# A change to a kernel

A Trainium2 kernel in Tile. Each change is traced through the code before it is run; then its result is given, and at the end why.

## The inputs

From the reference program:

~~~python
D_MODEL = 1024
BATCH = 1
SEQ = 2048
DEPTH = 1
DEC_BATCH = 1
DEC_SEQ = 256
PAST_LEN = 128
HEAD_DIM = D_MODEL // 16
N_HEADS = 8
N_KV_HEADS = 2
GQA_GROUP = N_HEADS // N_KV_HEADS
WINDOW = 128
BLOCK = 128
N_FOURIER_GROUPS = 4
FOURIER_GROUP_WIDTH = D_MODEL // 16
N_MEM = 256
N_MEM_HEADS = 4
ATTN_WIDTH = N_HEADS * HEAD_DIM
KV_WIDTH = N_KV_HEADS * HEAD_DIM
FOURIER_WIDTH = N_FOURIER_GROUPS * FOURIER_GROUP_WIDTH
MEM_WIDTH = N_MEM_HEADS * HEAD_DIM
MIX_WIDTH = ATTN_WIDTH + FOURIER_WIDTH + MEM_WIDTH
IN_WIDTH = ATTN_WIDTH + 2 * KV_WIDTH + FOURIER_WIDTH + MEM_WIDTH
D_FF = 4 * D_MODEL
EPS = 1e-6
NEG_INF = -1e30
kernel_name = "hymba_style_window_gqa_fnet_memory_encoder"
_drawn_inputs = setup_inputs
def setup_inputs(seed: int = 0) -> dict:
    key = jax.random.key(seed)
    ks = jax.random.split(key, 16)
    f32 = jnp.float32
    def gain(k, shape):
        return 1.0 + 0.02 * jax.random.normal(k, shape, f32)
    return {
        'x_prompt': jax.random.normal(ks[0], (BATCH, SEQ, D_MODEL), f32),
        'x_sample': jax.random.normal(ks[1], (DEC_BATCH, DEC_SEQ, D_MODEL), f32),
        'mem_prompt': jax.random.normal(ks[2], (BATCH, N_MEM, D_MODEL), f32),
        'mem_sample': jax.random.normal(ks[3], (DEC_BATCH, N_MEM, D_MODEL), f32),
        'g_mix': gain(ks[4], (DEPTH, D_MODEL)),
        'w_in': jax.random.normal(ks[5], (DEPTH, D_MODEL, IN_WIDTH), f32) * D_MODEL ** -0.5,
        'g_mem': gain(ks[6], (DEPTH, D_MODEL)),
        'w_mem_kv': jax.random.normal(ks[7], (DEPTH, D_MODEL, 2 * MEM_WIDTH), f32) * D_MODEL ** -0.5,
        'sinks': 0.5 * jax.random.normal(ks[8], (DEPTH, N_HEADS), f32),
        'g_grp': gain(ks[9], (DEPTH, MIX_WIDTH)),
        'w_out': jax.random.normal(ks[10], (DEPTH, MIX_WIDTH, D_MODEL), f32) * MIX_WIDTH ** -0.5,
        'g_ffn': gain(ks[11], (DEPTH, D_MODEL)),
        'w_ff1': jax.random.normal(ks[12], (DEPTH, D_MODEL, D_FF), f32) * D_MODEL ** -0.5,
        'w_ff2': jax.random.normal(ks[13], (DEPTH, D_FF, D_MODEL), f32) * D_FF ** -0.5,
        'g_final': gain(ks[14], (D_MODEL,)),
    }
def setup_inputs(seed=0):
    import zlib
    import numpy as np
    out = dict(_drawn_inputs(seed))
    spreads = {}
    factors = {'g_mix': 2.911,
     'g_mem': 4.924,
     'sinks': 36.392,
     'g_grp': 3.672,
     'g_ffn': 3.72,
     'g_final': 8.228}
    for name, (base, spread) in spreads.items():
        noise = np.random.default_rng([zlib.crc32(name.encode()), seed]).standard_normal(out[name].shape)
        drawn = base * np.exp(spread * noise) if base else spread * noise
        out[name] = __import__('jax').numpy.asarray(drawn.astype(out[name].dtype))
    for name, factor in factors.items():
        out[name] = (out[name] * factor).astype(out[name].dtype)
    return out
~~~

## The kernel

This version passes the check below. Parts that the changes do not touch are left out, as marked.

~~~python
from contextlib import ExitStack
import numpy as np
import concourse.bass as bass
import concourse.tile as tile
from concourse import mybir
from concourse._compat import with_exitstack
F32 = mybir.dt.float32
F32R = mybir.dt.float32r
BF16 = mybir.dt.bfloat16
AF = mybir.ActivationFunctionType
ALU = mybir.AluOpType
AX = mybir.AxisListType
PSUM = bass.MemoryType.PSUM
DRAM = bass.MemoryType.DRAM
P = 128
D = 1024
KT = D // P
S0, S1 = 2048, 256
T = S0 + S1
NB0, NB1 = S0 // P, S1 // P
NBLK = NB0 + NB1
NH, NMH, HD = 8, 4, 64
NQ = NH + NMH
INW = 1280
# ... lines 25 to 27 left out
BIG = 1e30
CH = 768
NCH = T // CH
CT = CH // P
# ... lines 32 to 38 left out
def _tables():
    ident = np.eye(P, dtype=np.float32)
# ... lines 41 to 44 left out
    bias = np.where(dist[:, None, :] <= P, slopes[None, :, None] * dist[:, None, :], np.float32(BIG))
    bias = np.ascontiguousarray(bias.astype(np.float32))
# ... lines 47 to 69 left out
def _channel_order():
    lo, mid, hi = [], [], []
# ... lines 72 to 80 left out
def trunk(ctx, tc, x, mem, w_in, w_mem, w_out, w1, w2, g_mix, g_mem, g_grp, g_ffn,
          g_final, sinks, ident_d, bias_d, cdft_d, seq_d, flip_d, y):
    nc = tc.nc
    pe, act, dve, pool, sp = nc.tensor, nc.scalar, nc.vector, nc.gpsimd, nc.sync
    def mm(out, lhsT, rhs, start, stop):
        pe.matmul(out, lhsT, rhs, start=start, stop=stop)
    def hi_of(out, src, scale=1.0):
        act.activation(out, src, AF.Copy, scale=scale)
    def lo_of(out, src, hi, eng=None):
        (eng or dve).tensor_tensor(out=out, in0=src, in1=hi.bitcast(F32), op=ALU.subtract)
    cpool = ctx.enter_context(tc.tile_pool(name="consts", bufs=1))
    dpool = ctx.enter_context(tc.tile_pool(name="scratch", bufs=1, space=DRAM))
    ident = cpool.tile([P, P], F32, name="ident")
# ... lines 94 to 96 left out
    Qd = dpool.tile([NBLK, P, NQ, P], F32R, name="Qd")
    Kd = dpool.tile([P, 2, 2, T], F32R, name="Kd")
    Vd = dpool.tile([NBLK, P, 2, 2, HD], F32R, name="Vd")
    Kmd = dpool.tile([2, P, NMH, 2, 2 * P], F32R, name="Kmd")
    Vmd = dpool.tile([2, P, 2, NMH, 2, HD], F32R, name="Vmd")
    Yd0 = dpool.tile([S0, 2 * P], F32, name="Yd0")
    Yd1 = dpool.tile([S1, 2 * P], F32, name="Yd1")
    X2d = dpool.tile([T, D], F32, name="X2d")
# ... lines 105 to 116 stand in the diff
        def norm_transposed(src, gbc, name):
            xs = []
# ... lines 119 to 125 stand in the diff
                dve.scalar_tensor_tensor(out=xt, in0=xt, scalar=st, in1=gbc, op0=ALU.mult, op1=ALU.mult)
                xs.append(xt)
            hh, hl = [], []
            for kp in range(KT // 2):
                ps = pst.tile([P, 2, 2, P], F32, tag="t", name=f"tp_{name}_{kp}")
                for j in range(2):
                    for i in range(2):
                        k = 2 * kp + j
# ... lines 134 to 142 left out
        def proj_T(ps, wh, wl, hh, hl):
            for k in range(KT):
                mm(ps, wh(k), hh[k], k == 0, False)
                mm(ps, wh(k), hl[k], False, False)
                mm(ps, wl(k), hh[k], False, k == KT - 1)
        def proj_N(ps, wh, wl, hh, hl, i):
            t = slice(i * P, (i + 1) * P)
            for k in range(KT):
                mm(ps, hh[k][:, t], wh(k), k == 0, False)
                mm(ps, hh[k][:, t], wl(k), False, False)
                mm(ps, hl[k][:, t], wh(k), False, k == KT - 1)
# ... lines 154 to 156 left out
        for kq in range(2):
            wm.append([fpool.tile([P, 4, 512], F32R, tag="F8", bufs=5, name=f"wm{c}_{kq}") for c in "hl"])
# ... lines 159 to 173 left out
        for r in range(2):
            if r == 1:
                memT.append(norm_transposed(mem[256:512, :], gmem, "m1"))
            hh, hl = memT[r]
# ... lines 178 to 192 left out
            psv = ps.rearrange("p i (h d) -> p i h d", h=NMH)
# ... lines 194 to 196 left out
        for k in range(KT):
            wh = apool.tile([P, INW], F32R, name=f"winh_{k}")
            wl = apool.tile([P, INW], F32R, name=f"winl_{k}")
            for a, b in ((0, 640), (640, 1280)):
                s = stage4k(f"wins_{k}_{a}")
                sp.dma_start(s[:, 0:b - a], w_in[k * P:(k + 1) * P, a:b])
                hi_of(wh[:, a:b], s[:, 0:b - a])
                lo_of(wl[:, a:b], s[:, 0:b - a], wh[:, a:b])
# ... lines 205 to 226 stand in the diff
                    pg = psg.tile([P, 2, 2, P], F32, tag="g", name=f"pg_{g}")
                    for i in range(2):
                        for m in range(2):
                            t = slice(i * P, (i + 1) * P)
# ... lines 231 to 238 stand in the diff
                    lo_of(kt[:, 1], ps[:, 0], kt[:, 0])
                    for dup in range(2):
                        for kv in range(2):
# ... lines 242 to 248 stand in the diff
                                 vt.rearrange("p b v l d -> p b (v l d)").bitcast(F32))
                else:
                    q = apool.tile([P, 2, 2, 2, P], F32R, tag="Qs", bufs=2, name=f"q_{g}_{mp}")
                    qv = q.rearrange("p b j e t -> p e j b t")
                    pv = ps.rearrange("p j (b t) -> p j b t", b=2)
                    for e in range(2):
                        a = slice(e * HD, (e + 1) * HD)
                        o = slice((1 - e) * HD, (2 - e) * HD)
                        for j in range(2):
                            act.activation(qv[a, e, j], pv[a, j], AF.Copy, scale=-0.125)
                            dve.scalar_tensor_tensor(out=qv[o, e, j], in0=pv[a, j], scalar=-0.125,
                                                     in1=qv[a, e, j].bitcast(F32), op0=ALU.mult, op1=ALU.subtract)
                    h0 = {0: 0, 1: 4, 4: 8}[mp]
                    sp.dma_start(Qd[2 * g:2 * g + 2, :, h0:h0 + 4].rearrange("b p h t -> p b (h t)").bitcast(F32),
                                 q.rearrange("p b j e t -> p b (j e t)").bitcast(F32))
        for g in range(8):
            group(g)
        flip = fpool.tile([P, P], F32, name="flip")
# ... lines 267 to 277 stand in the diff
            seq = fpool.tile([P, 2, 2, P], F32R, tag="seq", bufs=2, name=f"seq_{ti}")
            pool.dma_start(seq, seq_d[ti])
            Mh = fpool.tile([P, 2, 2, P], F32R, tag="Mh", bufs=2, name=f"Mh_{ti}")
            Ml = fpool.tile([P, 2, 2, P], F32R, tag="Ml", bufs=2, name=f"Ml_{ti}")
            po = psg.tile([P, 2, P], F32, tag="g", name=f"po_{ti}")
            if M2 is not None:
                M = M1
                hi_of(Mh, M)
# ... lines 286 to 297 left out
                        mm(po[:, :, cc], seq[:, c, l], mt[:, 0, :, cc], n == 0, n == 2)
            yr = fpool.tile([P, 256], F32, tag="yr", bufs=2, name=f"yr_{ti}")
            qs = fpool.tile([P, 2, 62], F32, tag="qs", bufs=1, name=f"qs_{ti}")
            act.activation(qs, po[:, :, 66:128], AF.Copy)
            sub(yr[:, 0:124].rearrange("p (m c) -> p m c", m=2), po[:, :, 0:62], qs)
            add(yr[:, 132:256].rearrange("p (m c) -> p m c", m=2), po[:, :, 0:62], qs)
            act.activation(yr[:, 124:132].rearrange("p (m c) -> p m c", m=2), po[:, :, 62:66], AF.Copy)
            st = fpool.tile([P, 1], F32, tag="fst", bufs=2, name=f"fst_{ti}")
# ... lines 306 to 330 stand in the diff
        fg = f8("ffg")
        for j in range(1, 4):
            sub(fg[:, j - 1], o[:, j], o[:, 8 - j])
            add(fg[:, j + 2], o[:, j], o[:, 8 - j])
        f = lambda j: fg[:, j - 1]
        gg = lambda j: fg[:, j + 2]
        a = lambda j: ab[:, j]
# ... lines 338 to 347 left out
        p_, q_, pi_, qi_, r_, s_, ri_, si_ = (w[:, i] for i in range(8))
# ... lines 349 to 358 left out
        A, B = slice(0, 66), slice(66, 128)
        def pair(t1, re, ni_pos, ni_neg):
# ... lines 361 to 383 left out
        bneg = fpool.tile([P, 2 * P], F32, name="bneg")
        dve.tensor_scalar(out=bneg, in0=b(2), scalar1=-1.0, scalar2=0.0, op0=ALU.mult, op1=ALU.add)
        pair(2, lin(v[:, 4], C2, b(0), PL), lin(v[:, 5], C2, b(2), PL), lin(v[:, 5], -C2, bneg, PL))
        pair(6, lin(v[:, 4], -C2, b(0), PL), lin(v[:, 5], C2, bneg, PL), lin(v[:, 5], -C2, b(2), PL))
        z1 = fpool.tile([P, 2, 2 * P], F32, tag="M", bufs=2, name="z1")
        add(z1[:, 0], X1[:, 0], X1[:, 1])
        sub(z1[:, 1], X1[:, 0], X1[:, 1])
# ... lines 391 to 434 stand in the diff
            sp.dma_start(km.bitcast(F32), Kmd[r].bitcast(F32))
# ... lines 436 to 559 stand in the diff
                try:
                    next(feed[0])
# ... lines 562 to 625 stand in the diff
            return xs
        def transpose_tile(XT, xs, c, i):
            for g in range(2):
                t = ps_t.tile([P, 4, P], F32, tag="t", name=f"tf_{c}_{i}_{g}")
                for j in range(4):
                    pe.transpose(t[:, j], xs[:, (4 * g + j) * P:(4 * g + j + 1) * P], ident)
                h = XT[0][:, 4 * g:4 * g + 4, i * P:(i + 1) * P]
                l = XT[1][:, 4 * g:4 * g + 4, i * P:(i + 1) * P]
                hi_of(h, t)
# ... lines 635 to 641 stand in the diff
                    yield from transpose_tile(XT, xs, c, i)
            return XT, gen()
        GF = 2
        def ffn1(c, XT, f):
# ... lines 646 to 652 stand in the diff
                ns = slice(n * half, (n + 1) * half)
                for k in range(KT):
                    mm(ps, hv[:, k], XT[0][:, k, ns], k == 0, False)
# ... lines 656 to 665 stand in the diff
            return (hh, hl) + w
        def ffn2(c, acc, j, parts, side):
            for i in range(CT):
                ts_ = slice(i * P, (i + 1) * P)
                for n in range(2):
                    ns = slice(n * 512, (n + 1) * 512)
                    ps = ps_y.tile([P, 512], F32, tag="y", name=f"y_{c}_{j}_{i}_{n}")
                    last = len(parts) - 1
                    for q, (hh, hl, wh, wl) in enumerate(parts):
                        mm(ps, hh[:, ts_], wh[:, ns], q == 0, False)
                        mm(ps, hh[:, ts_], wl[:, ns], False, False)
                        mm(ps, hl[:, ts_], wh[:, ns], False, q == last)
                    if j == 0:
                        dve.tensor_copy(acc[i][:, ns], ps)
                    else:
                        add(acc[i][:, ns], acc[i][:, ns], ps)
                    if side is not None:
                        next(side, None)
                if j == NF // GF - 1:
# ... lines 685 to 694 stand in the diff
            sp.dma_start(y[r0:r0 + P, :], at)
        XT, g = make_xt(0)
# ... lines 697 to 703 stand in the diff
                parts = [ffn1(c, XT, j * GF + q) for q in range(GF)]
                if j == NF // GF - 1 and c + 1 < NCH:
                    XTn, side = make_xt(c + 1)
                if prev is not None:
                    ffn2(c, acc, j - 1, prev, side)
                prev = parts
            ffn2(c, acc, NF // GF - 1, prev, side)
            if c + 1 < NCH:
# ... lines 712 to 717 stand in the diff
    v = {n: np.asarray(a) for n, a in inputs.items()}
    order = _channel_order()
    rows = np.concatenate([np.arange(512), 512 + order, np.arange(768, 1024)])
    ident, bias, cdft, seq = _tables()
    feeds = [
        ("x", np.concatenate([v["x_prompt"][0], v["x_sample"][0]], axis=0)),
        ("mem", np.concatenate([v["mem_prompt"][0], v["mem_sample"][0]], axis=0)),
# ... lines 725 to 743 left out
    for name, a in feeds:
        a = np.ascontiguousarray(a)
        arrays[f"in_{name}_dram"] = a
        args.append(nc.dram_tensor(f"in_{name}_dram", a.shape, mybir.dt.from_np(a.dtype), kind="ExternalInput").ap())
# ... lines 748 to 753 left out
~~~

## The check

Each version is built for the chip and then run in the instruction-level simulator with its race detector on. The run must end, and the outputs must be finite and agree with the reference within bounds. A version can fail by a data race, a semaphore race, a deadlock, NaN or inf, wrong values, a read of memory that it has not written, or a refusal by the build. The simulator fills memory that was never written with NaN and refuses most reads of bytes that still belong to an earlier tile. Tile gives a tile its slot at its first write; tiles of one tag take their slots in the order in which the code first writes them, while other ready work may be reordered; a deadlock over slots is found when the kernel is built. The race detector takes semaphore waits and drains, with what follows from them, as order. Queue order serves between TensorE's matmuls and transposes, except in the row-tile case below; on another engine it does not order a compute instruction's write after an earlier compute instruction's read, whatever the distance. It also counts as data races, when nothing orders them, two engines on one PSUM bank and 32-partition quadrant, reads included; two matmuls from different row tiles of one tiling mode into one bank and quadrant; and two Pool instructions in which different Q7 cores both read or both write the same 16 partitions, the cores being counted from each operand's start partition. A wait on an engine's compute instruction covers its earlier compute instructions. Most reads of SBUF or PSUM bytes last written under another tensor's name are refused, padding included.

## Change 1, to the kernel above

~~~diff
--- before.py
+++ after.py
@@ -105,12 +105,16 @@
     def rstd_of(st, width):
         pool.tensor_scalar(out=st, in0=st, scalar1=1.0 / width, scalar2=EPS, op0=ALU.mult, op1=ALU.add)
         pool.tensor_tensor(out=st, in0=st, in1=mhalf[:, 0:1], op=ALU.pow)
-    with ExitStack() as ph:
-        fpool = ph.enter_context(tc.tile_pool(name="four", bufs=1))
-        apool = ph.enter_context(tc.tile_pool(name="inproj", bufs=1))
-        pst = ph.enter_context(tc.tile_pool(name="ps_t", bufs=2, space=PSUM))
-        psm = ph.enter_context(tc.tile_pool(name="ps_m", bufs=4, space=PSUM))
-        psg = ph.enter_context(tc.tile_pool(name="ps_g", bufs=2, space=PSUM))
+    def region(stack, side, name, bufs=1, space=None):
+        kw = {} if space is None else {"space": space}
+        return stack.enter_context(tc.tile_pool(name=name, bufs=bufs, side=side, reuse_waits="tile", **kw))
+    left, right = ExitStack(), ExitStack()
+    if True:
+        fpool = region(left, "left", "four")
+        psg = region(left, "left", "ps_g", 2, PSUM)
+        apool = region(right, "right", "inproj")
+        pst = region(right, "right", "ps_t", 2, PSUM)
+        psm = region(right, "right", "ps_m", 4, PSUM)
         cdft = apool.tile([P, 2, P], F32R, name="cdft")
         def stage4k(name):
             return apool.tile([P, D], F32, tag="x", bufs=4, name=name)
@@ -119,7 +123,7 @@
             for i in range(2):
                 xt = stage4k(f"x_{name}_{i}")
                 sp.dma_start(xt, src[i * P:(i + 1) * P, :])
-                jk = apool.tile([P, D], BF16, tag="junk", bufs=1, name=f"jk_{name}_{i}")
+                jk = apool.tile([P, D], BF16, tag="Ks", bufs=1, name=f"jk_{name}_{i}")
                 st = apool.tile([P, 1], F32, tag="st", bufs=4, name=f"st_{name}_{i}")
                 act.activation(jk, xt, AF.Square, accum_out=st)
                 rstd_of(st, D)
@@ -205,22 +209,28 @@
             win.append((wh, wl))
         def winc(c, lo, hi):
             return lambda k: win[k][c][:, lo:hi]
-        X = [fpool.tile([P, 8, 2 * P], F32, tag="F8", bufs=5, name=f"X{i}") for i in range(2)]
+        def f8(name):
+            return fpool.tile([P, 8, 2 * P], F32, tag="F8", bufs=5, name=name)
+        TT = dve.tensor_tensor
+        def add(o, a, b):
+            TT(out=o, in0=a, in1=b, op=ALU.add)
+        def sub(o, a, b):
+            TT(out=o, in0=a, in1=b, op=ALU.subtract)
+        X = f8("X")
+        fe, fo = f8("fe"), f8("fo")
         X1 = fpool.tile([P, 2, 2 * P], F32, name="X1")
         def group(g):
             hh, hl = norm_transposed(x[g * 256:(g + 1) * 256, :], gmix, f"x{g}")
             cs = slice(g * 256, (g + 1) * 256)
             for mp in (3, 2, 0, 1, 4):
                 ps = psm.tile([P, 2, 256], F32, tag="m", name=f"pj_{g}_{mp}")
-                if mp == 2:
-                    proj_T(ps[:, 0], winc(0, 512, 640), winc(1, 512, 640), hh, hl)
-                    for i in range(2):
-                        proj_N(ps[:, 1, i * P:(i + 1) * P], winc(0, 640, 768), winc(1, 640, 768), hh, hl, i)
-                else:
+                if True:
                     for j in range(2):
                         m = 2 * mp + j
                         proj_T(ps[:, j], winc(0, m * P, (m + 1) * P), winc(1, m * P, (m + 1) * P), hh, hl)
                 if mp == 3:
+                    if g >= 4:
+                        xg = X1 if g == 8 else fpool.tile([P, 2, 2 * P], F32, tag="xg", bufs=1, name=f"xg_{g}")
                     u = [apool.tile([P, 2, 256], F32R, tag=f"u{c}", bufs=1, name=f"u{c}_{g}") for c in "hl"]
                     hi_of(u[0], ps)
                     lo_of(u[1], ps, u[0])
@@ -231,8 +241,12 @@
                             mm(pg[:, i, m], u[0][:, m, t], cdft[:, 0], True, False)
                             mm(pg[:, i, m], u[0][:, m, t], cdft[:, 1], False, False)
                             mm(pg[:, i, m], u[1][:, m, t], cdft[:, 0], False, True)
-                    dst = X[g // 4][:, (g % 4) * 2:(g % 4) * 2 + 2] if g < 8 else X1
+                    dst = X[:, g * 2:g * 2 + 2] if g < 4 else xg
                     act.activation(dst, pg.rearrange("p i m c -> p i (m c)"), AF.Copy)
+                    if 4 <= g < 8:
+                        js = slice(2 * (g - 4), 2 * (g - 4) + 2)
+                        add(fe[:, js], X[:, js], dst)
+                        sub(fo[:, js], X[:, js], dst)
                 elif mp == 2:
                     kt = apool.tile([P, 2, 256], F32R, tag="Ks", bufs=1, name=f"ks_{g}")
                     hi_of(kt[:, 0], ps[:, 0])
@@ -242,7 +256,12 @@
                             sp.dma_start(Kd[dup * HD:(dup + 1) * HD, kv, :, cs].bitcast(F32),
                                          kt[kv * HD:(kv + 1) * HD].bitcast(F32))
                     vt = apool.tile([P, 2, 2, 2, HD], F32R, tag="Vs", bufs=1, name=f"vs_{g}")
-                    psv = ps[:, 1].rearrange("p (i v d) -> p i v d", i=2, v=2)
+                    vT = apool.tile([P, 256], F32, tag="vT", bufs=1, name=f"vT_{g}")
+                    act.activation(vT, ps[:, 1], AF.Copy)
+                    pv = pst.tile([P, 2, P], F32, tag="t", name=f"pv_{g}")
+                    for i in range(2):
+                        pe.transpose(pv[:, i], vT[:, i * P:(i + 1) * P], ident)
+                    psv = pv.rearrange("p i (v d) -> p i v d", v=2)
                     hi_of(vt[:, :, :, 0], psv)
                     lo_of(vt[:, :, :, 1], psv, vt[:, :, :, 0])
                     sp.dma_start(Vd[2 * g:2 * g + 2].rearrange("b p v l d -> p b (v l d)").bitcast(F32),
@@ -267,11 +286,6 @@
         sp.dma_start(flip, flip_d)
         ggf = fpool.tile([P, 256], F32, name="ggf")
         sp.dma_start(ggf, g_grp[512:768].partition_broadcast(P))
-        TT = dve.tensor_tensor
-        def add(o, a, b):
-            TT(out=o, in0=a, in1=b, op=ALU.add)
-        def sub(o, a, b):
-            TT(out=o, in0=a, in1=b, op=ALU.subtract)
         def axpy(o, a, c, b, op):
             dve.scalar_tensor_tensor(out=o, in0=a, scalar=c, in1=b, op0=ALU.mult, op1=op)
         def emit_tile(ti, M1, M2, outs):
@@ -306,25 +320,21 @@
             jk = fpool.tile([P, 256], BF16, tag="fjk", bufs=1, name=f"fjk_{ti}")
             act.activation(jk, yr, AF.Square, accum_out=st)
             rstd_of(st, 256)
-            yn = fpool.tile([P, 256], F32, tag="yn", bufs=3, name=f"yn_{ti}")
+            yn = fpool.tile([P, 256], F32, tag="yn", bufs=2, name=f"yn_{ti}")
             dve.scalar_tensor_tensor(out=yn, in0=yr, scalar=st, in1=ggf, op0=ALU.mult, op1=ALU.mult)
             sp.dma_start(outs[0], yn)
             if len(outs) > 1:
-                ym = fpool.tile([P, 256], F32, tag="yn", bufs=3, name=f"ym_{ti}")
+                ym = fpool.tile([P, 256], F32, tag="yn", bufs=2, name=f"ym_{ti}")
                 for a, b, n in ((0, 132, 124), (124, 124, 8), (132, 0, 124)):
                     dve.scalar_tensor_tensor(out=ym[:, a:a + n], in0=yr[:, b:b + n], scalar=st,
                                              in1=ggf[:, a:a + n], op0=ALU.mult, op1=ALU.mult)
                 pr = psg.tile([P, 256], F32, tag="g", name=f"pr_{ti}")
                 pe.matmul(pr, flip, ym, start=True, stop=True)
-                yf = fpool.tile([P, 256], F32, tag="yn", bufs=3, name=f"yf_{ti}")
+                yf = fpool.tile([P, 256], F32, tag="yn", bufs=2, name=f"yf_{ti}")
                 act.activation(yf, pr, AF.Copy)
                 sp.dma_start(outs[1], yf)
-        def f8(name):
-            return fpool.tile([P, 8, 2 * P], F32, tag="F8", bufs=5, name=name)
-        e, o = f8("fe"), f8("fo")
-        add(e, X[0], X[1])
-        sub(o, X[0], X[1])
         group(8)
+        e, o = fe, fo
         ab = f8("fab")
         add(ab[:, 0:4], e[:, 0:4], e[:, 4:8])
         sub(ab[:, 4:8], e[:, 0:4], e[:, 4:8])
@@ -391,44 +401,38 @@
         Yv1 = Yd1.rearrange("(t r) c -> r t c", r=2)
         for t1 in range(2):
             emit_tile(9 + t1, z1[:, t1], None, [Yv1[t1]])
-    with ExitStack() as ph:
-        bp = ph.enter_context(tc.tile_pool(name="mix", bufs=1))
-        ps_s = ph.enter_context(tc.tile_pool(name="ps_s", bufs=2, space=PSUM))
-        ps_t = ph.enter_context(tc.tile_pool(name="ps_tt", bufs=2, space=PSUM))
-        ps_o = ph.enter_context(tc.tile_pool(name="ps_o", bufs=2, space=PSUM))
-        ps_p = ph.enter_context(tc.tile_pool(name="ps_p", bufs=2, space=PSUM))
-        bias = bp.tile([P, NH, 3 * P], F32, name="bias")
-        sp.dma_start(bias, bias_d)
+    right.close()
+    if True:
+        bp = region(right, "right", "mix")
+        ps_s = region(right, "right", "ps_s", 2, PSUM)
+        ps_t = region(right, "right", "ps_tt", 2, PSUM)
+        ps_o = region(right, "right", "ps_o", 2, PSUM)
+        bias = bp.tile([P, NH, 3 * P], BF16, name="bias")
+        pool.dma_start(bias, bias_d)
         nsink = bp.tile([P, NH], F32, name="nsink")
         sp.dma_start(nsink, sinks.partition_broadcast(P))
         dve.tensor_scalar(out=nsink, in0=nsink, scalar1=-1.0, scalar2=0.0, op0=ALU.mult, op1=ALU.add)
-        ggrp = bp.tile([P, D], F32, name="ggrp")
-        sp.dma_start(ggrp, g_grp.partition_broadcast(P))
-        so = []
-        for h in range(NH):
-            s = bp.tile([P, 386], F32, name=f"so{h}")
-            dve.tensor_copy(s[:, 0:1], nsink[:, h:h + 1])
-            dve.tensor_copy(s[:, 385:386], nsink[:, h:h + 1])
-            so.append(s)
-        def load_block(b):
-            first, last = b in (0, NB0), b in (NB0 - 1, NBLK - 1)
-            k0 = b if first else b - 1
-            nk = 3 - first - last
-            q = bp.tile([P, NQ, P], F32R, tag="q", bufs=2, name=f"qb_{b}")
-            sp.dma_start(q.bitcast(F32), Qd[b].bitcast(F32))
-            kk = bp.tile([P, 2, 2, 3 * P], F32R, tag="kk", bufs=2, name=f"kb_{b}")
-            sp.dma_start(kk[:, :, :, 0:nk * P].bitcast(F32), Kd[:, :, :, k0 * P:(k0 + nk) * P].bitcast(F32))
-            vv = bp.tile([P, 3, 2, 2, HD], F32R, tag="vv", bufs=2, name=f"vb_{b}")
-            sp.dma_start(vv[:, 0:nk].rearrange("p b v l d -> p b (v l d)").bitcast(F32),
-                         Vd[k0:k0 + nk].rearrange("b p v l d -> p b (v l d)").bitcast(F32))
-            yt = bp.tile([P, D], F32, tag="y", bufs=2, name=f"y_{b}")
-            r = b >= NB0
-            src = Yd1[(b - NB0) * P:(b - NB0 + 1) * P] if r else Yd0[b * P:(b + 1) * P]
-            sp.dma_start(yt[:, 512:768], src)
-            xt = bp.tile([P, D], F32, tag="xr", bufs=3, name=f"xr_{b}")
-            sp.dma_start(xt, x[b * P:(b + 1) * P, :])
-            stt = bp.tile([P, 32], F32, tag="stats", bufs=3, name=f"stats_{b}")
-            return dict(b=b, c0=P if first else 0, nk=nk, q=q, k=kk, v=vv, y=yt, x=xt, st=stt)
+        def load_pair(b0):
+            r = b0 >= NB0
+            first = b0 in (0, NB0)
+            last = b0 + 2 in (NB0, NBLK)
+            ka, kz = b0 - (not first), b0 + 2 + (not last)
+            nk = kz - ka
+            kk = bp.tile([P, 2, 2, 4 * P], F32R, tag="kk", bufs=2, name=f"kb_{b0}")
+            sp.dma_start(kk[:, :, :, 0:nk * P].bitcast(F32), Kd[:, :, :, ka * P:kz * P].bitcast(F32))
+            vv = bp.tile([P, 4, 2, 2, HD], F32R, tag="vv", bufs=2, name=f"vb_{b0}")
+            pair = []
+            for b in (b0, b0 + 1):
+                q = bp.tile([P, NQ, P], F32R, tag="q", bufs=3, name=f"qb_{b}")
+                sp.dma_start(q.bitcast(F32), Qd[b].bitcast(F32))
+                if b == b0:
+                    sp.dma_start(vv[:, 0:nk].rearrange("p b v l d -> p b (v l d)").bitcast(F32),
+                                 Vd[ka:kz].rearrange("b p v l d -> p b (v l d)").bitcast(F32))
+                lo = max(b - 1, ka)
+                hi = min(b + 2, kz)
+                stt = bp.tile([P, 40], F32, tag="stats", bufs=4, name=f"stats_{b}")
+                pair.append(dict(b=b, r=r, j0=lo - ka, nk=hi - lo, c0=(lo - b + 1) * P, q=q, k=kk, v=vv, st=stt))
+            return pair
         memkv = {}
         def load_mem(r):
             km = bp.tile([P, NMH, 2, 2 * P], F32R, tag="km", bufs=1, name=f"km_{r}")
@@ -436,124 +440,178 @@
             vm = bp.tile([P, 2, NMH, 2, HD], F32R, tag="vm", bufs=1, name=f"vm_{r}")
             sp.dma_start(vm.bitcast(F32), Vmd[r].bitcast(F32))
             memkv[r] = (km, vm)
-        wo = []
-        def load_wo(k):
-            wh = bp.tile([P, D], F32R, name=f"woh_{k}")
-            wl = bp.tile([P, D], F32R, name=f"wol_{k}")
-            s = bp.tile([P, D], F32, tag="xr", bufs=3, name=f"wos_{k}")
-            sp.dma_start(s, w_out[k * P:(k + 1) * P, :])
-            hi_of(wh, s)
-            lo_of(wl, s, wh, pool)
-            wo.append((wh, wl))
-        def stage_a(B, u):
+        def ptile(name):
+            return bp.tile([P, 512], F32, tag="p", bufs=4, name=name)
+        def a_win(B, u):
+            b, st, n, c0 = B["b"], B["st"], B["nk"] * P, B["c0"]
+            s = ps_s.tile([P, 3 * P], F32, tag="s", name=f"s_{b}_{u}")
+            ks = slice(B["j0"] * P, B["j0"] * P + n)
+            for l in range(2):
+                mm(s[:, 0:n], B["q"][:, u], B["k"][:, u // 4, l, ks], l == 0, l == 1)
+            p = ptile(f"p_{b}_{u}")
+            dve.tensor_tensor_reduce(out=p[:, 0:n], in0=s[:, 0:n], in1=bias[:, u, c0:c0 + n],
+                                     scale=1.0, scalar=nsink[:, u:u + 1], op0=ALU.add, op1=ALU.min,
+                                     accum_out=st[:, u:u + 1])
+            act.activation(p[:, 0:n], p[:, 0:n], AF.Exp, bias=st[:, u:u + 1], scale=-1.0,
+                           accum_out=st[:, 12 + u:13 + u])
+            return p
+        def a_mem(pair, h):
+            b0 = pair[0]["b"]
+            km, _ = memkv[pair[0]["r"]]
+            s = ps_s.tile([P, 2, 256], F32, tag="s", name=f"sm_{b0}_{h}")
+            p = ptile(f"pm_{b0}_{h}")
+            for i, B in enumerate(pair):
+                for l in range(2):
+                    mm(s[:, i], B["q"][:, NH + h], km[:, h, l], l == 0, l == 1)
+            for i, B in enumerate(pair):
+                st, o = B["st"], NH + h
+                dve.tensor_reduce(out=st[:, o:o + 1], in_=s[:, i], axis=AX.X, op=ALU.min)
+                act.activation(p[:, i * 256:(i + 1) * 256], s[:, i], AF.Exp, bias=st[:, o:o + 1], scale=-1.0,
+                               accum_out=st[:, 12 + o:13 + o])
+            return p
+        def b_win(B, u, p):
+            b, nk = B["b"], B["nk"]
+            t = ps_t.tile([P, 4, P], F32, tag="t", name=f"t_{b}_{u}")
+            for j in range(nk):
+                pe.transpose(t[:, j], p[:, j * P:(j + 1) * P], ident)
+            if u % 4 == 0:
+                B["pt"] = [bp.tile([P, 3, 4, P], F32R, tag=f"pt{c}", bufs=2, name=f"pt{c}_{b}_{u}") for c in "hl"]
+            h, l = (x[:, 0:nk, u % 4] for x in B["pt"])
+            hi_of(h, t[:, 0:nk])
+            lo_of(l, t[:, 0:nk], h)
+        def b_mem(pair, h, p):
+            b0 = pair[0]["b"]
+            t = ps_t.tile([P, 2, 2, P], F32, tag="t", name=f"tm_{b0}_{h}")
+            for j in range(2):
+                for i in range(2):
+                    pe.transpose(t[:, j, i], p[:, i * 256 + j * P:i * 256 + (j + 1) * P], ident)
+            mh = bp.tile([P, 2, 256], F32R, tag="pmh", bufs=2, name=f"pmh_{b0}_{h}")
+            ml = bp.tile([P, 2, 256], F32R, tag="pml", bufs=2, name=f"pml_{b0}_{h}")
+            tv = t.rearrange("p j i t -> p j (i t)")
+            hi_of(mh, tv)
+            lo_of(ml, tv, mh)
+            return mh, ml
+        def evac_o(po, name):
+            ot = bp.tile([P, 4, P], F32, tag="ot", bufs=2, name=name)
+            act.activation(ot, po, AF.Copy)
+            return ot
+        def combine(B, heads, srcs, name):
+            st, yt = B["st"], B["y"]
+            po = ps_o.tile([P, 4, 2, HD], F32, tag="o", name=name)
+            for i, src in enumerate(srcs):
+                pe.transpose(po[:, i].rearrange("p l d -> p (l d)"), src, ident)
+            ol = bp.tile([P, 4, HD], F32, tag="ol", bufs=2, name=f"l{name}")
+            act.activation(ol, po[:, :, 1], AF.Copy)
+            c0 = heads * HD if heads < NH else 768
+            ys = yt[:, c0:c0 + 256].rearrange("p (h d) -> p h d", d=HD)
+            TT(out=ol, in0=po[:, :, 0], in1=ol, op=ALU.add)
+            TT(out=ys, in0=ol, in1=st[:, 12 + heads:16 + heads].unsqueeze(2).to_broadcast([P, 4, HD]), op=ALU.mult)
+        def recip(B, a, n):
+            st = B["st"]
+            dve.reciprocal(out=st[:, 12 + a:12 + a + n], in_=st[:, 12 + a:12 + a + n])
+        def c_win(B, kv):
             b, st = B["b"], B["st"]
-            if u < NH:
-                n = B["nk"] * P
-                s = ps_s.tile([P, 3 * P], F32, tag="s", name=f"s_{b}_{u}")
-                for l in range(2):
-                    mm(s[:, 0:n], B["q"][:, u], B["k"][:, u // 4, l, 0:n], l == 0, l == 1)
-                c0 = B["c0"]
-                dve.tensor_tensor_reduce(out=so[u][:, 1 + c0:1 + c0 + n], in0=s[:, 0:n], in1=bias[:, u, c0:c0 + n],
-                                         scale=1.0, scalar=nsink[:, u:u + 1], op0=ALU.add, op1=ALU.min,
-                                         accum_out=st[:, u:u + 1])
-                p = bp.tile([P, 512], F32, tag="p", bufs=4, name=f"p_{b}_{u}")
-                a = (0, 1 + n) if (c0 == 0 and n < 384) else (1 + c0, 386)
-                act.activation(p[:, a[0]:a[1]], so[u][:, a[0]:a[1]], AF.Exp, bias=st[:, u:u + 1], scale=-1.0,
-                               accum_out=st[:, 12 + u:13 + u])
-                return p[:, 1 + c0:1 + c0 + n]
-            c = u - NH
-            km, _ = memkv[b >= NB0]
-            s = ps_s.tile([P, 2, 256], F32, tag="s", name=f"s_{b}_{u}")
-            for i in range(2):
-                for l in range(2):
-                    mm(s[:, i], B["q"][:, NH + 2 * c + i], km[:, 2 * c + i, l], l == 0, l == 1)
-            o = NH + 2 * c
-            dve.tensor_reduce(out=st[:, o:o + 2], in_=s, axis=AX.X, op=ALU.min)
-            p = bp.tile([P, 512], F32, tag="p", bufs=4, name=f"p_{b}_{u}")
-            for i in range(2):
-                act.activation(p[:, i * 256:(i + 1) * 256], s[:, i], AF.Exp, bias=st[:, o + i:o + i + 1], scale=-1.0,
-                               accum_out=st[:, 12 + o + i:13 + o + i])
-            return p
-        def stage_b(B, u, p):
-            n = p.shape[1]
-            t = ps_t.tile([P, 512], F32, tag="t", name=f"t_{B['b']}_{u}")
-            for j in range(n // P):
-                pe.transpose(t[:, j * P:(j + 1) * P], p[:, j * P:(j + 1) * P], ident)
-            h = bp.tile([P, 512], F32R, tag="pth", bufs=3, name=f"pth_{B['b']}_{u}")
-            l = bp.tile([P, 512], F32R, tag="ptl", bufs=3, name=f"ptl_{B['b']}_{u}")
-            hi_of(h[:, 0:n], t[:, 0:n])
-            lo_of(l[:, 0:n], t[:, 0:n], h[:, 0:n])
-            return h, l
-        def stage_c(B, u, h, l):
+            h, l = B["pt"]
+            po = ps_o.tile([P, 4, P], F32, tag="o", name=f"ot_{b}_{kv}")
+            pf = po.rearrange("p h t -> p (h t)")
+            nk = B["nk"]
+            for j in range(nk):
+                w = B["v"][:, B["j0"] + j, kv].rearrange("p l d -> p (l d)")
+                mm(pf, w, h[:, j].rearrange("p h t -> p (h t)"), j == 0, False)
+                mm(pf, w, l[:, j].rearrange("p h t -> p (h t)"), False, j == nk - 1)
+            ot = evac_o(po, f"ots_{b}_{kv}")
+            es = slice(28 + 4 * kv, 32 + 4 * kv)
+            hs = slice(4 * kv, 4 * kv + 4)
+            sub(st[:, es], st[:, hs], nsink[:, hs])
+            act.activation(st[:, es], st[:, es], AF.Exp)
+            add(st[:, 12 + 4 * kv:16 + 4 * kv], st[:, 12 + 4 * kv:16 + 4 * kv], st[:, es])
+            recip(B, 4 * kv, 4)
+            if kv == 0:
+                ytile(B)
+            return lambda: combine(B, 4 * kv, [ot[:, i] for i in range(4)], f"o_{b}_{kv}")
+        def ytile(B):
+            if "y" in B:
+                return
             b = B["b"]
-            if u == 0:
-                B["o"] = ps_o.tile([P, NH, HD], F32, tag="o", name=f"o_{b}")
-            if u == NH:
-                B["om"] = ps_o.tile([P, NMH, HD], F32, tag="o", name=f"om_{b}")
-            if u < NH:
-                nj = B["nk"]
-                v = lambda j, c: B["v"][:, j, u // 4, c]
-                todo = [(B["o"][:, u], 0, v)]
-            else:
-                nj = 2
-                vm = memkv[b >= NB0][1]
-                todo = []
-                for i in range(2):
-                    hd = 2 * (u - NH) + i
-                    todo.append((B["om"][:, hd], 2 * i, lambda j, c, hd=hd: vm[:, j, hd, c]))
-            for out, j0, v in todo:
-                for j in range(nj):
-                    cs = slice((j0 + j) * P, (j0 + j + 1) * P)
-                    mm(out, h[:, cs], v(j, 0), j == 0, False)
-                    mm(out, h[:, cs], v(j, 1), False, False)
-                    mm(out, l[:, cs], v(j, 0), False, j == nj - 1)
-            if u == NH - 1:
-                finish(B, 0, NH, "o", 0, 512, 24)
-            if u == NH + 1:
-                finish(B, NH, NMH, "om", 768, 256, 25)
-        def finish(B, h0, nh, key, c0, w, si):
-            b, st, yt = B["b"], B["st"], B["y"]
-            dve.reciprocal(out=st[:, 12 + h0:12 + h0 + nh], in_=st[:, 12 + h0:12 + h0 + nh])
-            ys = yt[:, c0:c0 + w]
-            TT(out=ys.rearrange("p (h d) -> p h d", d=HD), in0=B[key],
-               in1=st[:, 12 + h0:12 + h0 + nh].unsqueeze(2).to_broadcast([P, nh, HD]), op=ALU.mult)
-            jk = bp.tile([P, 512], BF16, tag="jk", bufs=1, name=f"jk_{b}_{h0}")
+            B["y"] = bp.tile([P, D], F32, tag="y", bufs=3, name=f"y_{b}")
+            src = Yd1[(b - NB0) * P:(b - NB0 + 1) * P] if B["r"] else Yd0[b * P:(b + 1) * P]
+            sp.dma_start(B["y"][:, 512:768], src)
+        def c_mem(pair, h, mh, ml):
+            b0 = pair[0]["b"]
+            vm = memkv[pair[0]["r"]][1]
+            if h % 2 == 0:
+                pair[0]["mo"] = ps_o.tile([P, 2, 256], F32, tag="o", name=f"otm_{b0}_{h}")
+            po = pair[0]["mo"]
+            for j in range(2):
+                w = vm[:, j, h].rearrange("p l d -> p (l d)")
+                mm(po[:, h % 2], w, mh[:, j], j == 0, False)
+                mm(po[:, h % 2], w, ml[:, j], False, j == 1)
+            if h % 2 == 1:
+                pair[0].setdefault("ot", []).append(evac_o(po.rearrange("p a (b t) -> p (a b) t", b=2), f"otms_{b0}_{h}"))
+            if h < 3:
+                return None
+            ots = pair[0]["ot"]
+            def fin():
+                for i, B in enumerate(pair):
+                    ytile(B)
+                    recip(B, NH, NMH)
+                    combine(B, NH, [ots[g // 2][:, (g % 2) * 2 + i] for g in range(4)], f"om_{B['b']}")
+                    normalise(B, 768, 256, 25)
+            return fin
+        def normalise(B, c0, w, si):
+            b, st = B["b"], B["st"]
+            ys = B["y"][:, c0:c0 + w]
+            jk = bp.tile([P, 512], BF16, tag="ol", bufs=2, name=f"jk_{b}_{si}")
             act.activation(jk[:, 0:w], ys, AF.Square, accum_out=st[:, si:si + 1])
             rstd_of(st[:, si:si + 1], w)
-            dve.scalar_tensor_tensor(out=ys, in0=ys, scalar=st[:, si:si + 1], in1=ggrp[:, c0:c0 + w],
+            dve.scalar_tensor_tensor(out=ys, in0=ys, scalar=st[:, si:si + 1], in1=wctx["g"][:, c0:c0 + w],
                                      op0=ALU.mult, op1=ALU.mult)
         def stage_e(B):
             b = B["b"]
             B["yT"] = []
             for g in range(2):
-                t = ps_t.tile([P, 512], F32, tag="t", name=f"ty_{b}_{g}")
+                t = ps_t.tile([P, 4, P], F32, tag="t", name=f"ty_{b}_{g}")
                 for j in range(4):
-                    pe.transpose(t[:, j * P:(j + 1) * P], B["y"][:, (4 * g + j) * P:(4 * g + j + 1) * P], ident)
-                h = bp.tile([P, 512], F32R, tag="yth", bufs=3, name=f"yth_{b}_{g}")
-                l = bp.tile([P, 512], F32R, tag="ytl", bufs=3, name=f"ytl_{b}_{g}")
+                    pe.transpose(t[:, j], B["y"][:, (4 * g + j) * P:(4 * g + j + 1) * P], ident)
+                h = bp.tile([P, 4, P], F32R, tag="yth", bufs=3, name=f"yth_{b}_{g}")
+                l = bp.tile([P, 4, P], F32R, tag="ytl", bufs=3, name=f"ytl_{b}_{g}")
                 hi_of(h, t)
                 lo_of(l, t, h)
                 B["yT"].append((h, l))
+        wo = []
+        wctx = {}
+        def open_out():
+            left.close()
+            wp = region(left, "left", "wout")
+            wctx["g"] = wp.tile([P, D], F32, name="ggrp")
+            sp.dma_start(wctx["g"], g_grp.partition_broadcast(P))
+            wctx["ps"] = region(left, "left", "ps_p", 2, PSUM)
+            for k in range(KT):
+                wh = wp.tile([P, D], F32R, name=f"woh_{k}")
+                wl = wp.tile([P, D], F32R, name=f"wol_{k}")
+                s = bp.tile([P, D], F32, tag="xr", bufs=2, name=f"wos_{k}")
+                sp.dma_start(s, w_out[k * P:(k + 1) * P, :])
+                hi_of(wh, s)
+                lo_of(wl, s, wh, pool)
+                wo.append((wh, wl))
         def outproj(B):
             b = B["b"]
+            xt = bp.tile([P, D], F32, tag="xr", bufs=2, name=f"xr_{b}")
+            sp.dma_start(xt, x[b * P:(b + 1) * P, :])
             for n in range(2):
-                ps = ps_p.tile([P, 512], F32, tag="p", name=f"op_{b}_{n}")
+                ps = wctx["ps"].tile([P, 512], F32, tag="p", name=f"op_{b}_{n}")
                 ns = slice(n * 512, (n + 1) * 512)
                 for k in range(KT):
                     h, l = B["yT"][k // 4]
-                    cs = slice((k % 4) * P, (k % 4 + 1) * P)
                     wh, wl = wo[k]
-                    mm(ps, h[:, cs], wh[:, ns], k == 0, False)
+                    mm(ps, h[:, k % 4], wh[:, ns], k == 0, False)
                     yield
-                    mm(ps, h[:, cs], wl[:, ns], False, False)
+                    mm(ps, h[:, k % 4], wl[:, ns], False, False)
                     yield
-                    mm(ps, l[:, cs], wh[:, ns], False, k == KT - 1)
+                    mm(ps, l[:, k % 4], wh[:, ns], False, k == KT - 1)
                     yield
-                add(B["x"][:, ns], B["x"][:, ns], ps)
-            sp.dma_start(X2d[b * P:(b + 1) * P, :], B["x"])
-        NU = NH + 2
-        blocks = {}
-        pend_a, pend_b = {}, {}
+                add(xt[:, ns], xt[:, ns], ps)
+            sp.dma_start(X2d[b * P:(b + 1) * P, :], xt)
         feed = []
         def drain(n):
             while n > 0 and feed:
@@ -562,64 +620,87 @@
                     n -= 1
                 except StopIteration:
                     feed.pop(0)
-        order = list(range(NBLK))
-        total = NBLK * NU
+        units = []
+        for b0 in range(0, NBLK, 2):
+            units += [("w", b0, 0, h) for h in range(NH)]
+            units += [("m", b0, 0, h) for h in range(NMH)]
+            units += [("w", b0, 1, h) for h in range(NH)]
+        NU = 2 * NH + NMH
+        pairs = {0: load_pair(0)}
+        load_mem(0)
+        pend_a, pend_b, later = {}, {}, {}
         LA, LB = 2, 3
-        estart = {}
-        for n in range(total + LB + 30):
-            bi, u = divmod(n, NU)
-            if n < total:
-                b = order[bi]
-                if u == 0:
-                    if bi == 0:
-                        load_mem(0)
-                    if b == NB0:
-                        load_mem(1)
-                    if bi == 0:
-                        blocks[b] = load_block(b)
-                        for k in range(KT):
-                            load_wo(k)
-                if u == 2 and bi + 1 < NBLK:
-                    blocks[order[bi + 1]] = load_block(order[bi + 1])
-                pend_a[n] = stage_a(blocks[b], u)
-            if 0 <= n - LA < total:
-                b2, u2 = divmod(n - LA, NU)
-                pend_b[n - LA] = stage_b(blocks[order[b2]], u2, pend_a.pop(n - LA))
-            if 0 <= n - LB < total:
-                b3, u3 = divmod(n - LB, NU)
-                stage_c(blocks[order[b3]], u3, *pend_b.pop(n - LB))
-                if u3 == NU - 1:
-                    estart[n + 2] = order[b3]
-            if n in estart:
-                Bk = blocks[estart.pop(n)]
-                stage_e(Bk)
-                feed.append(outproj(Bk))
-            else:
-                drain(6)
+        def at(n, f):
+            later.setdefault(n, []).append(f)
+        def done(B):
+            normalise(B, 0, 512, 24)
+        def start_out(B):
+            stage_e(B)
+            feed.append(outproj(B))
+        n = 0
+        while n < len(units) + LB or later:
+            if n < len(units):
+                kind, b0, i, h = units[n]
+                if n % NU == 2 and b0 + 2 < NBLK:
+                    pairs[b0 + 2] = load_pair(b0 + 2)
+                if kind == "m" and b0 == NB0 and h == 0:
+                    load_mem(1)
+                pend_a[n] = a_win(pairs[b0][i], h) if kind == "w" else a_mem(pairs[b0], h)
+            m = n - LA
+            if 0 <= m < len(units):
+                kind, b0, i, h = units[m]
+                if kind == "w":
+                    b_win(pairs[b0][i], h, pend_a.pop(m))
+                else:
+                    pend_b[m] = b_mem(pairs[b0], h, pend_a.pop(m))
+            m = n - LB
+            if 0 <= m < len(units):
+                kind, b0, i, h = units[m]
+                if kind == "w" and h % 4 == 3:
+                    B = pairs[b0][i]
+                    at(n + 1, c_win(B, h // 4))
+                    if h == 7:
+                        at(n + 1, lambda B=B: done(B))
+                        if i == 1:
+                            at(n + 3, lambda B=B: start_out(B))
+                if kind == "m":
+                    f = c_mem(pairs[b0], h, *pend_b.pop(m))
+                    if f:
+                        at(n + 1, f)
+                        at(n + 3, lambda B=pairs[b0][0]: start_out(B))
+            for f in later.pop(n, []):
+                f()
+            if n == 10:
+                open_out()
+            drain(6)
+            n += 1
         drain(10 ** 9)
-    with ExitStack() as ph:
-        fp = ph.enter_context(tc.tile_pool(name="ffn", bufs=1))
-        ps_t = ph.enter_context(tc.tile_pool(name="ps_ft", bufs=2, space=PSUM))
-        ps_h = ph.enter_context(tc.tile_pool(name="ps_fh", bufs=4, space=PSUM))
-        ps_y = ph.enter_context(tc.tile_pool(name="ps_fy", bufs=2, space=PSUM))
-        gffn = fp.tile([P, D], F32, name="gffn")
+    right.close()
+    left.close()
+    if True:
+        rp = region(right, "right", "ffn_r")
+        lp = region(left, "left", "ffn_l")
+        ps_t = region(right, "right", "ps_ft", 2, PSUM)
+        ps_h = region(right, "right", "ps_fh", 4, PSUM)
+        ps_y = region(left, "left", "ps_fy", 2, PSUM)
+        gffn = rp.tile([P, D], F32, name="gffn")
         sp.dma_start(gffn, g_ffn.partition_broadcast(P))
-        gfin = fp.tile([P, D], F32, name="gfin")
+        gfin = rp.tile([P, D], F32, name="gfin")
         sp.dma_start(gfin, g_final.partition_broadcast(P))
         def load_w(src, f, nm, tag, bufs):
-            s = fp.tile([P, D], F32, tag="wst", bufs=3, name=f"{nm}s_{f}")
+            s = rp.tile([P, D], F32, tag="wst", bufs=3, name=f"{nm}s_{f}")
             sp.dma_start(s, src[f])
-            h = fp.tile([P, D], F32R, tag=tag + "h", bufs=bufs, name=f"{nm}h_{f}")
-            l = fp.tile([P, D], F32R, tag=tag + "l", bufs=bufs, name=f"{nm}l_{f}")
+            h = (rp if tag == "w1" else lp).tile([P, D], F32R, tag=tag + "h", bufs=bufs, name=f"{nm}h_{f}")
+            l = (rp if tag == "w1" else lp).tile([P, D], F32R, tag=tag + "l", bufs=bufs, name=f"{nm}l_{f}")
             hi_of(h, s)
             lo_of(l, s, h, pool)
             return h, l
         def norm_tile(c, i):
             r0 = c * CH + i * P
-            xs = fp.tile([P, D], F32, tag="xs", bufs=3, name=f"xs_{c}_{i}")
+            xs = rp.tile([P, D], F32, tag="xs", bufs=3, name=f"xs_{c}_{i}")
             sp.dma_start(xs, X2d[r0:r0 + P, :])
-            jk = fp.tile([P, D], BF16, tag="fjk", bufs=1, name=f"fj_{c}_{i}")
-            st = fp.tile([P, 1], F32, tag="fst", bufs=4, name=f"fs_{c}_{i}")
+            jk = rp.tile([P, D], BF16, tag="fjk", bufs=1, name=f"fj_{c}_{i}")
+            st = rp.tile([P, 1], F32, tag="fst", bufs=4, name=f"fs_{c}_{i}")
             act.activation(jk, xs, AF.Square, accum_out=st)
             rstd_of(st, D)
             dve.scalar_tensor_tensor(out=xs, in0=xs, scalar=st, in1=gffn, op0=ALU.mult, op1=ALU.mult)
@@ -635,7 +716,7 @@
                 lo_of(l, t, h)
                 yield
         def make_xt(c):
-            XT = [fp.tile([P, KT, CH], F32R, name=f"XT{q}_{c}", tag=f"XT{q}", bufs=1) for q in "hl"]
+            XT = [rp.tile([P, KT, CH], F32R, name=f"XT{q}_{c}", tag=f"XT{q}", bufs=1) for q in "hl"]
             def gen():
                 for i in range(CT):
                     xs = norm_tile(c, i)
@@ -646,7 +727,7 @@
             h, l = load_w(w1, f, f"w1_{c}", "w1", 2)
             hv = h.rearrange("p (k m) -> p k m", k=KT)
             lv = l.rearrange("p (k m) -> p k m", k=KT)
-            r = fp.tile([P, CH], F32, tag="r", bufs=2, name=f"r_{c}_{f}")
+            r = lp.tile([P, CH], F32, tag="r", bufs=2, name=f"r_{c}_{f}")
             half = CH // 2
             for n in range(2):
                 ps = ps_h.tile([P, half], F32, tag="h", name=f"h_{c}_{f}_{n}")
@@ -656,10 +737,10 @@
                     mm(ps, hv[:, k], XT[1][:, k, ns], False, False)
                     mm(ps, lv[:, k], XT[0][:, k, ns], False, k == KT - 1)
                 act.activation(r[:, ns], ps, AF.Relu)
-            a = fp.tile([P, CH], F32, tag="a", bufs=2, name=f"a_{c}_{f}")
+            a = lp.tile([P, CH], F32, tag="a", bufs=2, name=f"a_{c}_{f}")
             dve.tensor_tensor(out=a, in0=r, in1=r, op=ALU.mult)
-            hh = fp.tile([P, CH], F32R, tag="hh", bufs=4, name=f"hh_{c}_{f}")
-            hl = fp.tile([P, CH], F32R, tag="hl", bufs=4, name=f"hl_{c}_{f}")
+            hh = lp.tile([P, CH], F32R, tag="hh", bufs=4, name=f"hh_{c}_{f}")
+            hl = lp.tile([P, CH], F32R, tag="hl", bufs=4, name=f"hl_{c}_{f}")
             hi_of(hh, a)
             lo_of(hl, a, hh)
             w = load_w(w2, f, f"w2_{c}", "w2", 4)
@@ -685,10 +766,10 @@
                     final(c, acc[i], i)
         def final(c, at, i):
             r0 = c * CH + i * P
-            xr = fp.tile([P, D], F32, tag="xs", bufs=3, name=f"xf_{c}_{i}")
+            xr = rp.tile([P, D], F32, tag="xs", bufs=3, name=f"xf_{c}_{i}")
             sp.dma_start(xr, X2d[r0:r0 + P, :])
             add(at, at, xr)
-            st = fp.tile([P, 1], F32, tag="fst", bufs=4, name=f"ff_{c}_{i}")
+            st = rp.tile([P, 1], F32, tag="fst", bufs=4, name=f"ff_{c}_{i}")
             act.activation(xr, at, AF.Square, accum_out=st)
             rstd_of(st, D)
             dve.scalar_tensor_tensor(out=at, in0=at, scalar=st, in1=gfin, op0=ALU.mult, op1=ALU.mult)
@@ -697,7 +778,7 @@
         for _ in g:
             pass
         for c in range(NCH):
-            acc = [fp.tile([P, D], F32, tag="acc", bufs=8, name=f"acc_{c}_{i}") for i in range(CT)]
+            acc = [lp.tile([P, D], F32, tag="acc", bufs=8, name=f"acc_{c}_{i}") for i in range(CT)]
             prev = None
             side = None
             for j in range(NF // GF):
@@ -712,6 +793,8 @@
                 for _ in side:
                     pass
                 XT = XTn
+        right.close()
+        left.close()
 def kernel(**inputs):
     import concourse.bacc as _bacc
     from concourse.bass_utils import run_bass_kernel_spmd as _run
~~~

### Trace

1. The diff, hunk by hunk.
 - Pools: `region` opens pools on a `left` or `right` side with `reuse_waits="tile"`. "four" and "ps_g" go left, "inproj", "ps_t" and "ps_m" right.
 - `junk` is dropped; `jk` now uses tag `Ks`.
 - `X` becomes one F8 tile, and `fe`, `fo` are filled per group from `xg` (2048 B, one buffer).
 - mp == 2: V is projected transposed, copied to `vT` (1024 B) and transposed by the PE into `pv` (tag `t`).
 - `add`/`sub`/`f8` move up; `yn` goes from 3 to 2 buffers.
 - Mix phase: bf16 `bias`, `load_pair`, `a_win`, `a_mem`, `b_win`, `b_mem`, `c_win`, `c_mem`, `combine`, `normalise`, `open_out`, and a new unit schedule. New tags are `pth`/`ptl` as [P,3,4,P], `pmh`/`pml`, `ot` and `ol`.
 - FFN: tiles are split between `rp` and `lp`; both stacks close at the end.

2. PSUM banks. Phase 1: ps_t 2 + ps_m 4 + ps_g 2 = 8. Phase 2: ps_s 2 + ps_tt 2 + ps_o 2 = 6 beside ps_g 2, then beside ps_p 2 after `left.close()`, so 8. FFN: 2 + 4 + 2 = 8. Every new PSUM tile is at most 2048 B. The count fits.

3. SBUF in phase 1. The changes are -2048 (`junk`), -1024 (`yn`), +2048 (`xg`), +1024 (`vT`): net 0. `jk` is [P,1024] bf16 = 2048 B, the size of `kt`. No growth.

4. SBUF in phase 2, right side, in bytes: bias 6144, nsink 32, kk 16384, vv 8192, q 18432, stats 640, km 8192, vm 4096, p 8192, pth + ptl 24576, pmh + pml 8192, ot 4096, ol 2048, y 12288, yth + ytl 12288, xr 8192. Total 141984. With "wout" (4096 + 65536 = 69632) the sum is 211616 of about 212,800, leaving about 1,200 for "consts", of which `ident` is 512. That fits unless the left-out lines 94 to 96 add over about 700 B. Beside "four", the printed tiles come to about 69184, but lines of that part are left out, so that total cannot be formed from the print. FFN: about 100480 + 102400 = 202880, as before the split.

5. Could X/fe/fo go wrong? For g = 0..3, `dst = X[:, 2g:2g+2]`. For g = 4, js = 0:2 and `add(fe[:, js], X[:, js], dst)` reads X columns written at g = 0. For g = 7, js = 6:8. X is complete by then, and g = 8 writes `X1` only. The same sums as before result; `e, o = fe, fo` follows.

6. V transposed: `proj_T` into ps[:, 1] with m = 5 covers columns 640:768, V's columns. `pv[:, i]` is [tokens, 128 channels], and (v d) with v = 2 matches `vt[:, :, :, 0]`. The values agree.

7. The bf16 bias: `pool.dma_start(bias, bias_d)` casts. The Trainium skill's DMA page allows a cast only in a GpSimd-issued DMA, and this is one. The slopes are in left-out lines; integer distances up to 128 fit bf16's significand, and BIG only has to stay huge. No failure shows in the printed lines.

8. Sink: st[u] = min(nsink, s + bias), and the exponential's sum excludes the sink. `sub(st[:, es], st[:, hs], nsink[:, hs])` followed by Exp gives exp(min - nsink), the sink's term, which is added before `recip`. Columns 28..35 lie inside 40. Algebraically equal to the old sink columns.

9. Names by step: `normalise` reads `wctx["g"]`. Head 7 of block 0 is unit 7, handled with LB = 3 at n = 10, with `done` at n = 11. `open_out()` runs at the end of n = 10. Set in time.

10. Schedule by hand, LA = 2 and LB = 3. Within one n the order is a(n), b(n-2), c(n-3).
 - n = 2: `b_win(B0, 0)`; u % 4 == 0 sets `B["pt"]` to pth_0_0/ptl_0_0.
 - n = 3, 4, 5: `b_win` for u = 1, 2, 3 fills the other head columns `x[:, 0:nk, u % 4]`.
 - n = 6: m = 4, `b_win(B0, 4)`; 4 % 4 == 0, so `B["pt"] = [bp.tile(...)...]` replaces the pair by pth_0_4/ptl_0_4, and only head column 0 of it is written. Next m = n - LB = 3: kind "w", h % 4 == 3, so `at(n + 1, c_win(B, h // 4))` calls `c_win(B, 0)` at once.

11. What does `c_win(B0, 0)` read? Its line is `h, l = B["pt"]`, taken at n = 6 after the replacement, so it names pth_0_4/ptl_0_4. Then `mm(pf, w, h[:, j].rearrange("p h t -> p (h t)"), ...)` streams all 4 × 128 columns for j = 0, 1 (nk = 2 for block 0). Columns of heads 1, 2, 3 are first written by `b_win` for u = 5, 6, 7 at n = 7, 8, 9, later in the code.

12. Could something save it? Is the call deferred to n + 1? No: `c_win(...)` is an argument, evaluated immediately; only the returned lambda waits. Even a deferral would keep the wrong dictionary entry. Could the later writes be ordered ahead? Dependencies follow program order: the matmul comes first, so the u = 5..7 writes are write-after-read against it. pth has two slots; pth_0_4 takes the second, never filled by any pt tile. Its bytes were never written or last belonged to an "inproj" tile. Thus 3/4 of the operand is unwritten under that name.

13. Other occurrences: kv = 1 of block 0 is unit 7, at n = 10, where b(8) is a memory unit, so `B["pt"]` is intact. Block 1's h = 3 is unit 15, at n = 18, where b(16) is head 4: the same fault. It recurs in every block, and the pth_b_0 tiles are never read.

14. Remaining slots: `p` holds 3 live of 4; `y` is freed by `stage_e` at n = 17 and 25, within 3; `yth` (3, two per block) is read for the last time by n = 24, before the next `stage_e` at 25; `xr` is used serially. No slot cycle is seen.

15. Ranking. The stale-dictionary read is certain on every schedule and is met in the first attention group. The unwritten or foreign bytes are read by the PE before NaN or wrong values could reach an output. The only earlier risk is the build refusing for space beside "four", which the printed lines cannot settle. The forecast is a refused read of memory not written in pth_0_4/ptl_0_4.

Verdict before the run: it reads memory that it has not written, or goes out of bounds (chance of passing: 3 in 100).

### Result

The version read memory that it had not written, or went out of bounds.

~~~text
RuntimeError: Attempt to read data for sbuf tensor pth_0_4_4326 (id: 432) accessed memory that's potentially conflicting with
  - winh_2_455 (line 202, id: 59)
~~~

## Trying a fix

Steps 10 to 12 found this fault: pth_0_4_4326 (id 432) is the replacement tile, and winh_2_455 (id 59, line 202) the "inproj" tile still owning its bytes. The entry must be keyed by head group, in writer and reader; that also cures step 13.

~~~diff
--- before.py
+++ after.py
@@ -476,6 +476,6 @@
                 pe.transpose(t[:, j], p[:, j * P:(j + 1) * P], ident)
             if u % 4 == 0:
-                B["pt"] = [bp.tile([P, 3, 4, P], F32R, tag=f"pt{c}", bufs=2, name=f"pt{c}_{b}_{u}") for c in "hl"]
-            h, l = (x[:, 0:nk, u % 4] for x in B["pt"])
+                B["pt", u // 4] = [bp.tile([P, 3, 4, P], F32R, tag=f"pt{c}", bufs=2, name=f"pt{c}_{b}_{u}") for c in "hl"]
+            h, l = (x[:, 0:nk, u % 4] for x in B["pt", u // 4])
             hi_of(h, t[:, 0:nk])
             lo_of(l, t[:, 0:nk], h)
@@ -512,5 +512,5 @@
         def c_win(B, kv):
             b, st = B["b"], B["st"]
-            h, l = B["pt"]
+            h, l = B["pt", kv]
             po = ps_o.tile([P, 4, P], F32, tag="o", name=f"ot_{b}_{kv}")
             pf = po.rearrange("p h t -> p (h t)")
~~~

`c_win(B, 0)` now reads the pair that heads 0 to 3 filled, and `c_win(B, 1)` the other. Two slots suffice: pth_0_0 is last read at n = 6, and pth_1_0 is first written at n = 14. No space is added. The remaining risk lies in code after n = 6 that the stopped run never checked, such as the reuse of space in `open_out`, the FFN split or a race; the printed schedule shows no second fault. Chance of passing: 77 in 100.

The patched version passed the check.

The pass confirms that the refused read is gone and that the check finds no later fault; the patched version was not run on a chip. The patch cures the fault: each head group keeps its own entry. It adds no order or space, and gives up nothing of the change. No other place needs mending: `pair[0]["mo"]` is replaced only at even `h`, after its reader ran. The writer and reader edits were not tested apart.

## Why change 1 failed

A lookup in `B` takes the tile stored last when that line runs, and dependencies follow program order, so a later write cannot supply an earlier read. The refusal of such bytes comes from the stated check. A chip would be harmed, as the code settles: heads 1 to 3 would use stale bytes, and head 0 would use head 4's probabilities. Before the change, `stage_b` returned `h, l` per unit and `pend_b.pop(n - LB)` handed that pair to `stage_c`.

The trace in hindsight. The forecast was right. Steps 10 to 12 decided it, and step 12 also foresaw that the bytes might have "last belonged to an "inproj" tile".

Step 1 has one false statement: "New tags are `pth`/`ptl`". The kernel before the change already had tags `pth` and `ptl`, as [P, 512] with three buffers; only shape and buffer count are new.

Step 13 has one false clause, that "the pth_b_0 tiles are never read". `lo_of(l, t[:, 0:nk], h)` in `b_win` reads them; it is the matmuls of `c_win` that never do.

Step 4 left the sum beside "four" and the rest of "consts" open because lines are left out, and step 7 left the slopes open. The run reached a simulated read, so the build found space. The patched version keeps the bf16 bias and passed, so its values stay within the bounds.

To carry over. When a software-pipelined loop hands tiles to a later stage through a shared dictionary key instead of a per-unit value, list, in the order in which the code runs, every store to the key between the one that the reader needs and the read, within one trip and across trips. Evaluate a call written as an argument, such as `at(n + 1, c_win(...))`, at the point where it stands.
